# A change to a kernel

A Trainium2 kernel in raw Bass. Each change is traced through the code before it is run; then its result is given, and at the end why.

## The inputs

From the reference program:

~~~python
D_MODEL = 1024
BATCH = 1
SEQ = 512
DEPTH = 1
CHUNK = 64
Q_BLOCK = 128
ROPE_THETA = 10000.0
NORM_EPS = 1e-6
DA_HEADS = 8
DA_HEAD_DIM = 64
DA_V_DIM = 2 * DA_HEAD_DIM
DA_QK_WIDTH = DA_HEADS * 2 * DA_HEAD_DIM
DA_V_WIDTH = DA_HEADS * DA_V_DIM
ML_HEADS = 4
ML_INNER = 2 * D_MODEL
ML_HEAD_DIM = ML_INNER // ML_HEADS
ML_CONV = 4
ML_QKV_BLOCK = 4
MEM_LEN = 256
CA_HEADS = 4
CA_HEAD_DIM = D_MODEL // CA_HEADS
CA_WIDTH = CA_HEADS * CA_HEAD_DIM
N_BRANCH = 3
IN_SIZES = (DA_QK_WIDTH, DA_QK_WIDTH, DA_V_WIDTH, ML_INNER, ML_INNER, CA_WIDTH, N_BRANCH * D_MODEL)
IN_WIDTH = DA_QK_WIDTH * 2 + DA_V_WIDTH + ML_INNER * 2 + CA_WIDTH + N_BRANCH * D_MODEL
N_EXPERTS = 32
TOP_K = 4
D_FF = D_MODEL
SWIGLU_LIMIT = 7.0
SWIGLU_ALPHA = 1.702
kernel_name = 'hybrid_diffattn_mlstm_memxattn_moe_block'
~~~

The reference program's inputs, by name, type and shape:

~~~text
x: float32 [1, 512, 1024]
mem: float32 [1, 256, 1024]
attn_norm_g: float32 [1, 1024]
w_in: float32 [1, 1024, 11264]
b_gate: float32 [1, 3072]
da_q_norm_g: float32 [1, 64]
da_k_norm_g: float32 [1, 64]
da_lambda_q1: float32 [1, 64]
da_lambda_k1: float32 [1, 64]
da_lambda_q2: float32 [1, 64]
da_lambda_k2: float32 [1, 64]
da_subln_g: float32 [1, 128]
ml_conv_w: float32 [1, 4, 2048]
ml_conv_b: float32 [1, 2048]
ml_wq: float32 [1, 512, 4, 4]
ml_wk: float32 [1, 512, 4, 4]
ml_wv: float32 [1, 512, 4, 4]
ml_w_if: float32 [1, 6144, 8]
ml_b_if: float32 [1, 8]
ml_out_norm_g: float32 [1, 2048]
ml_skip: float32 [1, 2048]
mem_norm_g: float32 [1, 1024]
ca_w_kv: float32 [1, 1024, 2048]
ca_q_norm_g: float32 [1, 256]
ca_k_norm_g: float32 [1, 256]
w_branch_da: float32 [1, 1024, 1024]
w_branch_ml: float32 [1, 2048, 1024]
w_branch_ca: float32 [1, 1024, 1024]
w_out: float32 [1, 1024, 1024]
ffn_norm_g: float32 [1, 1024]
router_w: float32 [1, 1024, 32]
router_b: float32 [1, 32]
w_gate_up: float32 [1, 32, 1024, 2048]
b_gate_up: float32 [1, 32, 2048]
w_down: float32 [1, 32, 1024, 1024]
b_down: float32 [1, 32, 1024]
~~~

## The kernel

This version passes the check below. Parts that the changes do not touch are left out, as marked.

~~~python
import math
from contextlib import ExitStack
import numpy as np
import concourse.bass as bass
from concourse import mybir
F32 = mybir.dt.float32
I32 = mybir.dt.int32
R32 = mybir.dt.float32r
ALU = mybir.AluOpType
ACT = mybir.ActivationFunctionType
AX = mybir.AxisListType.X
ds = bass.ds
P = 128
D = 1024
S = 512
# ... lines 16 to 24 left out
NE, TOPK, FF = 32, 4, 1024
# ... lines 26 to 34 left out
NS = 64
# ... lines 36 to 39 left out
COLS = {}
def _cols(layout):
    at = 0
    for name, n in layout:
        COLS[name] = (at, n)
        at += n
    return at
# ... lines 47 to 59 left out
class Core:
    def __init__(self, nc, ctx, A):
        self.nc, self.ctx, self.A = nc, ctx, A
# ... lines 63 to 68 left out
        self.chains = {e: nc.alloc_semaphore(f"{e}_steps") for e in ("dve", "act", "pool")}
# ... lines 70 to 73 left out
    def rounded(self, name, t, n=None, at=0):
        n = n or int(np.prod(t.shape[1:]))
        return self.nc.alloc_sbuf_tensor_at(name, [P, n], R32, offset=self.base[t.name] + 4 * at)
    def place(self, name, n, at, dt=F32, parts=P):
        t = self.nc.alloc_sbuf_tensor_at(name, [parts, n], dt, offset=at)
        self.base[t.name] = at
        return t
    def sem(self, name):
        self.sems.append(self.nc.alloc_semaphore(name))
# ... lines 83 to 87 left out
    def col(self, name, i=0, n=1):
        at = COLS[name][0]
        return self.cols[:, at + i:at + i + n]
# ... lines 91 to 101 left out
def refill(K, sp, q, i):
    sp.dma_start(K.wraw[:, i, :], K.A["w_units"][ds(q * 4 + i, 1)].rearrange("o p n -> (o p) n")).then_inc(K.s_unit[i], 16)
# ... lines 104 to 111 left out
    nc, A = K.nc, K.A
# ... lines 113 to 119 left out
    K.s_prep_lo, K.s_tab = s_lo, s_tab
# ... lines 121 to 150 left out
    K.mem_scaled, K.mem_turned = mem_scaled, mem_turned
    K.mem_hi = lambda act, k: keep_hi(act, KT + k)
    K.mem_lo = lambda dve, k: keep_lo(dve, KT + k)
# ... lines 154 to 234 left out
def stage_da(K, ctx):
    nc, A = K.nc, K.A
    sb = lambda n, s: K.sb("da_" + n, s, ctx=ctx)
    slab, s_w = K.da_slab, K.s_daw
# ... lines 239 to 273 left out
    def _(sp):
        for i in range(4):
            refill(K, sp, 0, i)
        with sp.Fori(1, NH // 2) as hp:
            for par in range(2):
                sp.wait_ge(s_proj, (hp * 2 + (par - 1)) * TT)
                sp.dma_start(slab[par][:], A["w_qkv"][ds(hp * 2 + par, 1)].rearrange("o p k n -> (o p) k n")
                             ).then_inc(s_w[par], 16)
# ... lines 282 to 414 left out
    def _(act):
# ... lines 416 to 433 left out
        def keep_y(h):
            act.wait_ge(s_yT, START + h + 1)
            y = K.y_daT[:, h * S:(h + 1) * S] if isinstance(h, int) else K.y_daT[:, ds(h * S, S)]
# ... lines 437 to 444 left out
        def slab_hi(n, par, i):
            if i == 0:
                act.wait_ge(s_w[par], 16 if isinstance(n, int) else (n - par) * 8 + 16)
# ... lines 448 to 613 left out
def stage_ca(K, ctx):
    nc, A = K.nc, K.A
# ... lines 616 to 637 left out
    K.s_ca_x, K.s_ca_y, K.s_ca_yk = s_xu, s_y, s_yk
# ... lines 639 to 848 left out
    def _(dve):
# ... lines 850 to 882 left out
        def keep_y(n):
            for j in range(4):
                dve.wait_ge(s_y, 4 * n + j + 1)
                nc.vector.tensor_copy(K.y_caT[:, ds((4 * n + j) * S, S)], yb[j % 2][:]).then_inc(s_yk, 1)
# ... lines 887 to 914 left out
def stage_ml(K, ctx):
    nc, A = K.nc, K.A
# ... lines 917 to 962 left out
    at = {what: n for n, what in enumerate(order)}
    def user(u):
        u -= QX * 4
        return at[("x", u)] if u < NX else at[("z", (u - NX) // CT, (u - NX) % CT)]
# ... lines 967 to 972 left out
    K.s_ml_pjk, K.n_ml_pj, K.s_ml_y, K.s_ml_u = s_pjk, len(order), s_y, s_u
# ... lines 974 to 988 left out
    def _(pe):
        def slot(what):
            n = at[what]
# ... lines 992 to 1045 left out
        def scores(h, j):
            if j == 0:
                pe.wait_ge(s_pjk, at[("kq", h, CT - 1)] + 1)
# ... lines 1049 to 1140 left out
    def _(act):
        def took(what):
            if at[what] < AHEAD:
                return xb[at[what]][:]
            act.wait_ge(s_pj, at[what] + 1 - AHEAD)
            return pj[at[what] % 2][:]
# ... lines 1147 to 1230 left out
    def _(pool):
# ... lines 1232 to 1247 left out
        for h in range(MLH):
# ... lines 1249 to 1258 left out
            for c in range(CT if h + 1 < MLH else 2):
                pool.wait_ge(s_u, h * CT + c + 1)
                pool.wait_ge(s_pjk, at[("z", h, c)] + 1)
# ... lines 1262 to 1265 left out
    def _(dve):
# ... lines 1267 to 1374 left out
        dve.wait_ge(s_pjk, at[("z", MLH - 1, CT - 1)] + 1)
# ... lines 1376 to 1381 left out
def stage_mix(K, ctx):
    nc, A = K.nc, K.A
# ... lines 1384 to 1396 left out
    YDA, YCA, YML, MIX = 0, 8, 16, 32
    place = {YDA: (K.y_daT[:], K.rounded("mix_da_lo", K.y_daT), yH[:, 0:KT * S]),
             YCA: (K.y_caT[:], K.rounded("mix_ca_lo", K.y_caT), yH[:, KT * S:]),
             YML: (K.xcT[:], K.rounded("mix_ml_lo", K.xcT), yH[:]),
             MIX: (mixT[:], K.rounded("mix_lo_mix", mixT), mixH[:])}
    def tile_hi(kind, k):
        src, _, hi = place[kind]
        at = ds(k * S, S)
        nc.scalar.activation(hi[:, at], src[:, at], ACT.Copy).then_inc(s_acast, 1)
    def tile_lo(dve, kind, k):
        src, lo, hi = place[kind]
        at = ds(k * S, S)
        dve.wait_ge(s_acast, kind + k + 1)
        nc.vector.tensor_tensor(lo[:, at], src[:, at], hi[:, at].bitcast(F32),
# ... lines 1411 to 1413 left out
    wxh, wxl, wx = yH[:, 0:KT * S], place[YCA][1], K.y_caT[:]
    hn = K.place("rt_hn", TT * D, K.base[yH.name] + 4 * KT * S)[:].rearrange("p (t d) -> p t d", t=TT)
    r0 = K.base[K.xcT.name]
    rt = lambda name, at, n, dt=F32, parts=P: K.place("rt_" + name, n, r0 + 4 * at, dt, parts)
    hnT = [rt(f"hnT{i}", i * D, D) for i in range(2)]
    G = [rt(f"spots{h}", at, 8 * P, R32)[:].rearrange("p (k t r) -> p k t r", k=TOPK, t=2) for h, at in enumerate((4096, 0))]
# ... lines 1420 to 1425 left out
    K.combT, K.bdn = rt("combT", 4096, S, R32, 3 * NE), rt("bdn_split", 5120, D, R32, 3 * NE)
# ... lines 1427 to 1430 left out
    top, at8, names = (rt(n, 7040 + i * 32, TT * 8, dt)[:].rearrange("p (t m) -> p t m", t=TT) for i, (n, dt) in enumerate(
# ... lines 1432 to 1435 left out
    row, rowl, ex = (rt(n, 7856 + i * 16, 16)[:].rearrange("p (k t) -> p k t", k=TOPK)
                     for i, n in enumerate(("row", "rowl", "ex")))
    ss, rs, den, tokf = (rt(n, 7904 + i * 8, m) for i, (n, m) in enumerate(
        (("ss", TT), ("rs", TT), ("den", TT), ("tokf", TT))))
    cnt, nbk, off, lim = (rt(n, 7952 + i * 8, m, parts=NE) for i, (n, m) in enumerate(
# ... lines 1441 to 1443 left out
    keys, above, seated = (rt(n, 8056 + i * NE, NE, parts=NE) for i, n in enumerate(("keys", "above", "seated")))
    key, rank, less = (rt(n, 8152 + 8 * i, 1, parts=NE) for i, n in enumerate(("key", "rank", "less")))
    (s_wx, s_xhi, s_xlo, s_c, s_ss, s_rs, s_hn, s_hd, s_tr, s_trk, s_lg, s_ind, s_pos, s_ex, s_exd, s_rw, s_oh, s_li,
     s_first, s_nb, s_off, s_cb, s_cbT, s_b1, s_bh, s_mhi, s_mlo, s_seat, s_seated, s_rg, s_tk, s_ls, s_dh, s_dl, s_ch) = (K.sem("rt_" + n) for n in (
         "out_units", "out_units_hi", "out_units_lo", "const", "sumsq", "rstd", "hn", "hn_stored", "hnT", "hnT_kept",
         "logits", "chosen", "places", "shifted", "exp", "told", "spots", "listed", "first", "blocks", "offsets",
         "shares", "sharesT", "bias_up", "bias_hi", "moe_hi", "moe_lo", "seat", "seated", "router_gain", "told_tokens",
# ... lines 1451 to 1453 left out
    b_t = lambda a, n=2: a.unsqueeze(1).broadcast_to([P, n, NE])
    b_ke = lambda a: a.unsqueeze(3).broadcast_to([P, TOPK, 2, NE])
    H = [slice(2 * h, 2 * h + 2) for h in range(2)]
    wide4 = wide[:].rearrange("p (k t e) -> p k t e", k=TOPK, t=TT)
    share = K.rec[:].bitcast(F32).rearrange("p (t k f) -> p k t f", t=TT, k=TOPK)[:, :, :, 2]
    lb, pb = K.banks[0:3:2], K.banks[1:6:4]
    block = K.block
    @block.sync
    def _(sp):
        def pairs(q):
            for i in range(RING):
                sp.wait_ge(s_y if i % 2 else s_g, q * 2 + (i // 2 - 1))
                refill(K, sp, q + Q0, i)
        with sp.Fori(1, CA0 // RING + 1) as q:
            pairs(q)
        sp.wait_ge(s_y, KT)
        sp.dma_start(h1, A["x"].rearrange("(t p) d -> p t d", p=P)).then_inc(s_x, 16)
        with sp.Fori(CA0 // RING + 1, ML0 // RING + 1) as q:
            pairs(q)
        sp.wait_ge(s_y, 2 * KT)
        sp.dma_start(wx.rearrange("p (u n) -> p u n", u=4),
                     A["w_units"][4 * Q0 + OUT0 + 4:4 * Q0 + OUT0 + 8].rearrange("u p n -> p u n")).then_inc(s_wx, 16)
        with sp.Fori(0, 2) as it:
            for u in range(12):
                s = it * 4 + u // 3
                if u % 3 == 1:
                    sp.wait_ge(s_half, s + 1)
                else:
                    sp.wait_ge(s_y if u % 3 else s_g, s + (2 * KT + 1))
                refill(K, sp, *unit(it * 3 + (ML0 // RING + 1 + Q0), u))
        for dst, name in ((braw[0:NE, :], "b_gu"), (braw[NE:2 * NE, :], "b_gu"), (gf[:], "g_ffn"), (rw[:], "rw"),
                          (rbias[:], "rb"), (eb[:], "eb"), (tri[:], "tri"), (iota[:], "iota"),
                          (tokf[:], "tokf"), (lim[:], "lim"), (bdn[0:NE, :], "b_dn"), (bdn[NE:2 * NE, :], "b_dn"),
# ... lines 1487 to 1502 stand in the diff
            pe.wait_ge(K.s_wlo, q * 4 + (Q0 * 4 + i + 1))
            for k in range(KT):
                if ready is not None:
                    pe.wait_ge(s_asplit, ready + k + 1)
                w = slice(k * P, (k + 1) * P)
                x = slice((k0 + k) * S, (k0 + k + 1) * S)
                wl, xl = wlo[:, i, w], lo[:, x]
                nc.tensor.matmul(bank[:], whi[:, i, w], hi[:, x], start=(k0 + k == 0), stop=False)
                nc.tensor.matmul(bank[:], whi[:, i, w], xl, start=False, stop=False)
                mm = nc.tensor.matmul(bank[:], wl, hi[:, x], start=False, stop=(k0 + k == depth - 1))
            return mm
        def step(s, par, q, off, kind, depth, ready_y=None):
            pe.wait_ge(s_sg, START - 1 + s)
            mm = product(gb[par], *unit(q, off), xH, xL, 0, KT)
            mm.then_inc(s_g, 1)
            pe.wait_ge(s_m, START - 1 + s)
            _, lo, hi = place[kind]
            for n in range(depth // KT):
                r = None if ready_y is None or (depth > KT and n == 0) else ready_y + n * KT
                mm = product(yb[par], *unit(q, off + 1 + n), hi, lo, n * KT, depth, r)
                if n + 1 < depth // KT:
                    mm.then_inc(s_half, 1)
            mm.then_inc(s_y, 1)
        pe.wait_ge(K.s_ml_pjk, K.n_ml_pj)
        for i in range(2):
            step(i, i, 0, 2 * i, YDA, KT, YDA if i == 0 else None)
        with pe.Fori(1, KT // 2) as it:
            for i in range(2):
                step(it * 2 + i, i, it, 2 * i, YDA, KT)
        pe.wait_ge(s_asplit, YML)
        with pe.Fori(KT // 2, KT) as it:
            for i in range(2):
                step(it * 2 + i, i, it, 2 * i, YCA, KT)
# ... lines 1536 to 1540 left out
        def out(bank, t, j, wh, wl):
            for k in range(2):
                a = slice((2 * j + k) * S + t * P, (2 * j + k) * S + (t + 1) * P)
                w = slice(k * 512, (k + 1) * 512)
                ml = place[MIX][1][:, a]
# ... lines 1546 to 1639 left out
    def _(act):
        chain = Chain(act, K.chains["act"])
        def sigmoid(s, par, col):
            act.wait_ge(s_sg, START - 1 + s)
            chain(nc.scalar.activation(bg[par][:], K.col("b_gate", 0, 24)[:, ds(col, 1)], ACT.Copy))
# ... lines 1645 to 1658 left out
                    tile_hi(nxt, it * 2 + (i - 2 * first))
                    sigmoid(it * 2 + i, i, it * 2 + i)
                chain.restart()
        act.wait_ge(s_y, 2 * KT)
        for k in range(KT, 2 * KT):
            tile_hi(YML, k)
        with act.Fori(0, 2) as it:
            for i in range(4):
                for n in range(3):
                    unit_hi(K, act, *unit(it * 3 + (ML0 // RING + Q0), 3 * i + 2 + n))
                sigmoid(it * 4 + (2 * KT + i), i % 2, it * 4 + (2 * KT + i))
                act.wait_ge(s_add, START + KT + it * 4 + (i + 1))
                tile_hi(MIX, it * 4 + i)
            chain.restart()
        for g in range(2, 4):
            unit_hi(K, act, *unit(OUT0 // RING + Q0, g))
        act.wait_ge(s_y, 3 * KT)
        act.wait_ge(s_wx, 16)
        for u in range(4):
            w = slice(u * 1024, (u + 1) * 1024)
            nc.scalar.activation(wxh[:, w], wx[:, w], ACT.Copy).then_inc(s_xhi, 1)
        act.wait_ge(s_b1, 1)
        nc.scalar.activation(K.moe_bias[0:64, :], braw[:], ACT.Copy).then_inc(s_bh, 1)
        nc.scalar.activation(bdt[NE:2 * NE, :], bdn[NE:2 * NE, :], ACT.Copy).then_inc(s_dh, 1)
        for i in (0, 2):
            nc.scalar.activation(K.bdn[i * NE:(i + 1) * NE, :], bdn[i * NE:(i + 1) * NE, :], ACT.Copy)
        def keep_hnT(t):
            act.wait_ge(s_tr, t + 1)
            if t == 1:
                act.wait_ge(s_dl, 1)
            if t >= 2:
                act.wait_ge(s_lg, t - 1)
            for i in range(2):
# ... lines 1692 to 1698 stand in the diff
            act.wait_ge(s_h, TT + t + 1)
            nc.scalar.activation(hn[:, t, :], h1[:, t, :], ACT.Square, accum_out=ss[:, t:t + 1]).then_inc(s_ss, 1)
            if 0 < t < 3:
                keep_hnT(t - 1)
            if t < 3:
                moe_hi(t)
            if t == 2:
                keep_hnT(2)
        keep_hnT(3)
        for h in range(2):
            act.wait_ge(s_ex, h + 1)
            nc.scalar.activation(ex[:, :, H[h]], ex[:, :, H[h]], ACT.Exp).then_inc(s_exd, 1)
            if h == 0:
                moe_hi(3)
        act.wait_ge(s_cbT, 1)
        nc.scalar.activation(K.combT[:], K.banks[4][0:3 * NE, :], ACT.Copy).then_inc(s_ch, 1)
    @block.gpsimd
    def _(pool):
        for used in (s_sg, s_m, s_add):
            pool.sem_inc(used, START)
        chain = Chain(pool, K.chains["pool"])
        pool.wait_ge(s_m, START + 3 * KT)
        pool.wait_ge(s_add, START + 2 * KT)
        chain(nc.gpsimd.memset(K.moe_bias[64:P, :].bitcast(F32), 0.0))
        chain(nc.gpsimd.memset(K.moe_Xg[:], 0.0))
        pool.wait_ge(s_c, CONSTS)
        rw3 = rw[:].rearrange("p (k e) -> p k e", k=KT)
        nc.gpsimd.tensor_tensor(rw3, rw3, K.col("g_ffn", 0, KT).unsqueeze(2).broadcast_to([P, KT, NE]), ALU.mult).then_inc(s_rg, 1)
        nc.gpsimd.tensor_copy(K.moe_sel[0][:], K.moe_pick[:, 0:1].broadcast_to([P, P]))
        for t in range(TT):
            pool.wait_ge(s_ss, t + 1)
            rstd(pool, nc, chain, rs[:, t:t + 1], ss[:, t:t + 1], D, K.half[:, 0:1]).then_inc(s_rs, 1)
        pool.wait_ge(s_hd, 16 * TT)
        pool.wait_ge(s_first, 1)
        nc.gpsimd.indirect_dma_start(K.moe_Xg[:], None, K.hn_d, bass.IndirectOffsetOnAxis(ap=K.first[:, 0, 0:1], axis=0),
                                     bounds_check=S - 1, oob_is_err=False).then_inc(K.s_Xg, 16)
        pool.sem_inc(K.s_LG, 1)
# ... lines 1736 to 1743 left out
    def _(dve):
        chain = Chain(dve, K.chains["dve"])
        def combine(s, par, c, branch):
            dve.wait_ge(s_sg, START + 1 + s)
            dve.wait_ge(s_y, s + 1)
            cols = mixT[:, ds(c * S, S)]
# ... lines 1750 to 1785 left out
        def moe_lo(u):
            dve.wait_ge(s_mhi, u + 1)
            nc.vector.tensor_tensor(K.moe_lo[u][:], K.moe_raw[u][:], K.moe_hi[u][:].bitcast(F32),
# ... lines 1789 to 1844 left out
        for t in range(TT - 1):
            add(1, t)
            if t:
                moe_lo(t - 1)
# ... lines 1849 to 1869 left out
        nc.vector.scalar_tensor_tensor(keys[:], K.banks[2][0:NE, NE:2 * NE], 64.0, tie, ALU.mult, ALU.add)
        chain(nc.vector.tensor_copy(cnt[:], K.banks[2][0:NE, 0:1]))
        chain(nc.vector.scalar_tensor_tensor(key[:], cnt[:], 64.0, tiec, ALU.mult, ALU.add))
        chain(nc.vector.tensor_scalar(above[:], keys[:], key[:], None, ALU.is_gt))
        chain(nc.vector.tensor_reduce(rank[:], above[:], AX, ALU.add))
        nc.vector.tensor_scalar(seated[:], seat, rank[:], None, ALU.is_equal).then_inc(s_seat, 1)
        chain(nc.vector.tensor_scalar(less[:], rank[:], NBIG - 0.5, float(P - NS), ALU.is_gt, ALU.mult))
        nc.vector.tensor_scalar(K.orec[:].rearrange("p (b f) -> p b f", f=2)[:, :, 1], orow, less[:], None, ALU.subtract)
        chain(nc.vector.tensor_tensor(cnt[:], cnt[:], less[:], ALU.add))
        chain(nc.vector.tensor_tensor(lim[:], cnt[:].broadcast_to([NE, 3]), lim[:], ALU.is_gt))
        nc.vector.tensor_reduce(nbk[:], lim[:], AX, ALU.add).then_inc(s_nb, 1)
        chain(nc.vector.tensor_tensor(wide4, oh, b_k(b_t(eb[:], TT), TT), ALU.mult))
        chain(nc.vector.tensor_reduce(rowl, wide4, AX, ALU.add))
        chain(nc.vector.tensor_tensor(rowl, rowl, row, ALU.add))
        nc.vector.tensor_copy(K.idx[:], rowl.rearrange("p k t -> p (k t)"))
        dve.wait_ge(s_off, 1)
        chain(nc.vector.tensor_copy(off[:], K.banks[5][0:NE, 0:1]))
        chain(nc.vector.tensor_scalar(lim[:], lim[:], -float(FAR), float(FAR), ALU.mult, ALU.add))
        for b in range(3):
            chain(nc.vector.tensor_scalar(lim[:, b:b + 1], lim[:, b:b + 1], off[:], float(b), ALU.add, ALU.add))
        nc.vector.tensor_copy(K.nover[:], K.banks[5][0:1, 8:9])
        dve.wait_ge(s_seated, 1)
        nc.vector.tensor_copy(K.order[:], K.banks[6][0:1, 0:NE])
        dve.wait_ge(s_ls, 1)
        for j in range(2):
            nc.vector.tensor_copy(K.first[j * NS:(j + 1) * NS, :, 3].bitcast(F32), K.banks[7][0:NS, 0:NE])
        nc.vector.tensor_copy(into(2).bitcast(F32), K.banks[7][:, 0:NE]).then_inc(s_first, 1)
        dve.wait_ge(s_ch, 1)
        nc.vector.tensor_tensor(K.combT[2 * NE:3 * NE, :], K.banks[4][2 * NE:3 * NE, :], K.combT[2 * NE:3 * NE, :].bitcast(F32),
                                ALU.subtract)
        nc.vector.tensor_copy(K.oidx[:], lim[:])
        chain.restart()
@staged
def stage_moe(K, ctx):
# ... lines 1904 to 1910 stand in the diff
    aTh, aTl = K.place("moe_aTh", FF, b1, R32), K.place("moe_aTl", FF, b1 + 4 * FF, R32)
    aTs = K.place("moe_aTs", HF, b1)
    XTh = [K.place("moe_XTh0", KT * P, b1 + 8 * FF, R32), K.rounded("moe_XTh1", K.y_daT, KT * P, 0)]
    XTl = [K.place("moe_XTl0", KT * P, b1 + 12 * FF, R32), K.rounded("moe_XTl1", K.y_daT, KT * P, KT * P)]
    XTs = K.place("moe_XTs", KT * NS, K.base[K.y_daT.name])
    Xg, LG = K.moe_Xg, K.moe_LG
    sel = K.moe_sel
    h1 = K.h1.rearrange("p (t d) -> p t d", t=TT)
    LS, LO_list = (sb(n, [P, 4], I32) for n in ("LS", "LO"))
    share = LS[:].bitcast(F32)
    Hb, Yb, Tb = K.banks[0:4], K.banks[4:6], K.banks[6:8]
    UP, GATE = Hb[0:2], Hb[2:4]
    (s_hi, s_lo, s_use, s_LS, s_XT, s_XTh, s_XTl, s_sel, s_sg, s_cl, s_a, s_aT, s_aTh, s_aTl,
     s_ys, s_sc, s_LO, s_bd, s_h1) = (K.sem("moe_" + n) for n in (
         "unit_hi", "unit_lo", "unit_used", "list_late", "XT", "XT_hi", "XT_kept", "bias_row",
         "silu", "up_clipped", "a", "aT", "aT_hi", "aT_kept", "y", "scattered", "over_list", "bias_down", "h1"))
    CAPPED = ALPHA * LIMIT / (1.0 + math.exp(-ALPHA * LIMIT))
    DOWN = range(4, 8)
    B = 12 * NE + 4
    SPLITS = 12 * NBIG
    ORDER = (0, 1, 2, 3, 8, 9, 10, 11, 4, 5, 6, 7)
    BIG_LAST = NBIG - 1
    def count(n, pos):
        if isinstance(n, int) and n == NE:
            return 12 * NE + (pos - 4) + 1
        return n * 12 + (pos + 1)
    def nth(b, off):
        return b * 12 + off
# ... lines 1939 to 1948 stand in the diff
    def lo(dve, h, ring, pos):
        dve.wait_ge(s_hi, h + 1)
        nc.vector.tensor_tensor(LO[pos][:], RAW[pos][:], HI[ring][:].bitcast(F32), ALU.subtract).then_inc(s_lo, 1)
    def before(n, off):
        if off < 2:
            return count(n - 2, 10 + off)
        if off < 6:
            return count(n - 1, 4 + off - 2)
        if off < 10:
            return count(n, off - 6)
        return count(n, off - 2)
    def place(off):
        return (0, 1, 2, 3, 8, 9, 10, 11, 4, 5, 6, 7)[off]
    def big_hi(act, n, off):
        pos = place(off)
        free = None if isinstance(n, int) and n == 0 and off < 6 else before(n, off)
        hi(act, off % 6, pos, n * 16 + 16, free)
    def big_lo(dve, b, off):
        lo(dve, nth(b, off), off % 6, place(off))
    END = [(NE - 1, p, NE, f) for p, f in zip(range(0, 4), ((30, 2), (30, 3), (30, 8), (30, 9)))] + \
          [(NE - 1, p, NE - 1, f) for p, f in zip(range(4, 8), ((30, 10), (30, 11), (31, 0), (31, 1)))] + \
          [(NE - 1, p, NE, f) for p, f in zip(range(8, 12), ((31, 2), (31, 3), (31, 4), (31, 5)))] + \
          [(NE, p, NE, f) for p, f in zip(range(4, 8), ((31, 6), (31, 7), (31, 8), (31, 9)))]
    END0 = nth(BIG_LAST, 0) - 4
    def end_hi(act, i):
        _, pos, landings, free = END[i]
        hi(act, (END0 + i) % 6, pos, landings * 16, count(*free))
    def end_lo(dve, i):
        lo(dve, END0 + i, (END0 + i) % 6, END[i][1])
    def cut(kk, j):
        return slice(kk * FF + j * HF, kk * FF + (j + 1) * HF)
    def unit(pe, h, ring, pos, banks, xh, xl, k0, start, stop, step=1):
        pe.wait_ge(s_lo, h + 1)
        for kk in range(2):
            x = slice((k0 + kk) * P, (k0 + kk + 1) * P)
            for j in range(2):
                w = cut(kk, j)
                nc.tensor.matmul(banks[j][:], xh[:, x], HI[ring][:, w], start=start and kk == 0, stop=False)
                nc.tensor.matmul(banks[j][:], xh[:, x], LO[pos][:, w], start=False, stop=False)
                mm = nc.tensor.matmul(banks[j][:], xl[:, x], HI[ring][:, w], start=False, stop=stop and kk == 1)
        mm.then_inc(s_use, step)
# ... lines 1990 to 1996 stand in the diff
                                      stop=stop and kk == 1)
        mm.then_inc(s_use, 1)
    def xs_up(k):
        return XTs[:, k * NS:(k + 1) * NS]
    def xs_down(k):
        at = k % 4 * P + k // 4 * NS
        return aTs[:, at:at + NS]
    def bias(par, banks, j0):
        for j in range(2):
            nc.tensor.matmul(banks[j][:], sel[par][:], K.moe_bias[:, (j0 + j) * HF:(j0 + j + 1) * HF], start=True, stop=False)
    def small_bias(par, bank, j0):
        for j in range(2):
            nc.tensor.matmul(half(bank, j), sel[par][:, 0:NS].bitcast(F32),
                             K.moe_bias[:, (j0 + j) * HF:(j0 + j + 1) * HF].bitcast(F32), start=True, stop=False)
    def turn_x(pe, n):
        pe.wait_ge(s_Xg, n * 16 + 16)
        if not (isinstance(n, int) and n < 2):
            pe.wait_ge(s_ys, n * 2 - 2)
        for k in range(KT):
            mm = nc.tensor.transpose(Yb[k // 4][:, k % 4 * P:(k % 4 + 1) * P], Xg[:, k * P:(k + 1) * P], K.ident[:])
        mm.then_inc(s_XT, 1)
    def up_ready(pe, n):
        pe.wait_ge(s_XTl, n + 1)
        pe.wait_ge(s_sel, n + 1)
        if not (isinstance(n, int) and n == 0):
            pe.wait_ge(s_cl, n * 2)
    def gate_ready(pe, n):
        if not (isinstance(n, int) and n == 0):
            pe.wait_ge(s_sg, n * 2)
    def bias_down(pe, t):
        for n in range(2):
            if t:
                pe.wait_ge(s_h1, t * 2 + n - 1)
# ... lines 2030 to 2036 left out
    def first_unit(pe):
# ... lines 2038 to 2042 left out
        for w in (HI[0], LO[0]):
# ... lines 2044 to 2047 left out
        for kk in range(2):
            for j in range(2):
                mm = nc.tensor.matmul(UP[j][:], XTl[0][:, x[kk]], HI[0][:, cut(kk, j)], start=False, stop=False)
# ... lines 2051 to 2082 left out
    def silu(act, n, h, step=1):
# ... lines 2084 to 2086 left out
        nc.scalar.activation(sg[:, h * HF:(h + 1) * HF], GATE[h][:], ACT.Silu, scale=ALPHA).then_inc(s_sg, step)
    def clip(dve, n, h, step=1):
# ... lines 2089 to 2091 left out
        nc.vector.tensor_scalar(um[:, h * HF:(h + 1) * HF], UP[h][:], 1.0 - LIMIT, 1.0 + LIMIT, ALU.max,
                                ALU.min).then_inc(s_cl, step)
    def swiglu(dve, n, h, step=1):
        cols = slice(h * HF, (h + 1) * HF)
# ... lines 2096 to 2100 left out
    def keep_a_hi(act, n, h):
# ... lines 2102 to 2104 left out
        nc.scalar.activation(aTh[:, h * HF:(h + 1) * HF], Tb[h][:], ACT.Copy, scale=1.0 / ALPHA).then_inc(s_aTh, 1)
    def keep_a_lo(dve, b, h):
        dve.wait_ge(s_aTh, b * 2 + (h + 1))
        cols = slice(h * HF, (h + 1) * HF)
# ... lines 2109 to 2131 left out
    def fetch(pool, n, entries, small=0):
        rows = NS if small else P
        if not (isinstance(n, int) and n == 0):
            hold(K, pool, s_XT, n)
        entry(pool, LG, s_LG, n, entries)
        nc.gpsimd.indirect_dma_start(Xg[0:rows, :], None, K.hn_d,
                                     bass.IndirectOffsetOnAxis(ap=LG[0:rows, 0:1], axis=0),
                                     bounds_check=S - 1, oob_is_err=False).then_inc(s_Xg, 16)
    def bias_row(pool, n, par, e, free, small=0):
        rows = NS if small else P
        if free is not None:
            hold(K, pool, s_use, free)
        nc.gpsimd.tensor_copy(sel[par][:, 0:rows], K.moe_pick[:, ds(e, 1)].broadcast_to([P, rows])).then_inc(s_sel, 1)
    def late(pool, n, entries, small=0):
        rows = NS if small else P
        if not (isinstance(n, int) and n == 0):
            hold(K, pool, s_sc, n * 16)
        entry(pool, LS, s_LS, n, entries)
        hold(K, pool, s_ys, n * 2 + 2)
        nc.gpsimd.indirect_dma_start(A["out"], bass.IndirectOffsetOnAxis(ap=LS[0:rows, 0:1], axis=0), y[0:rows, :], None,
                                     bounds_check=S - 1, oob_is_err=False, compute_op=ALU.add).then_inc(s_sc, 16)
    def overflow(eng, body, ready=None):
        count_ = eng.value_load(K.nover[0:1, 0:1], min_val=0, max_val=OVER)
        with eng.If(count_ > 0):
            if ready is not None:
                ready()
            with eng.Fori(0, OVER) as i:
                body(i, NE + i)
    def pairs(eng, small, big):
        with eng.Fori(0, PAIRS - 1) as it:
            small(it * 2 + 1, it)
            big(it * 2 + 2, it + 1, False)
        small(NE - 3, PAIRS - 1)
        big(NE - 2, PAIRS, True)
    with nc.Block(no_gpsimd_drain=True) as block:
        @block.sync
# ... lines 2168 to 2174 stand in the diff
                    load(sp, here if pos in DOWN else ahead, pos)
                    if first and pos == 3:
                        sp.wait_ge(s_h1, 2 * TT)
                        sp.dma_start(A["out"].rearrange("(t p) d -> p t d", p=P), h1).then_inc(K.s_acc, 16)
            refill(0, True)
# ... lines 2180 to 2192 stand in the diff
        @block.tensor
        def _(pe):
            def big_part(n, b, first, banks, par):
                for p in range(4):
                    unit(pe, nth(b, first + p), (first + p) % 6, place(first + p), banks, XTh[par], XTl[par], 2 * p,
                         False, p == 3)
                    yield p
            def small_part(n, first, bank):
                for p in range(4):
                    small_unit(pe, first + p, n * 16 + 16, bank, xs_up, 2 * p, False, p == 3)
                    yield p
            def small(n, it):
                up_ready(pe, n)
                small_bias(1, UP[0], 0)
                for p in small_part(n, 0, UP[0]):
                    if p == 1:
                        turn_a(pe, n - 1, 0)
                        turn_a(pe, n - 1, 1)
                for p in range(4):
                    if p % 2 == 0:
                        down_ready(pe, n - 1, p // 2)
                    unit(pe, nth(it, 8 + p), (8 + p) % 6, 4 + p, Yb, aTh, aTl, 2 * p, p == 0, p == 3)
                gate_ready(pe, n)
                small_bias(1, GATE[0], 2)
                for p in small_part(n, 8, GATE[0]):
                    if p == 1:
                        turn_x(pe, n + 1)
            def big(n, b, last):
                up_ready(pe, n)
                bias(0, UP, 0)
                for p in big_part(n, b, 0, UP, 0):
                    if p == 1:
                        turn_a(pe, n - 1, 0, 2)
                down_ready(pe, n - 1, 1)
# ... lines 2227 to 2289 left out
        def _(act):
# ... lines 2291 to 2344 left out
            def item(i, n):
                base = i * 12 + B
                def item_hi(q):
                    hi(act, q % 6, ORDER[q], n * 16 + 16, base + (q - 5 if q >= 6 else 0))
# ... lines 2349 to 2351 left out
                for h in range(2):
                    act.wait_ge(s_use, base + 8)
                    act.wait_ge(s_a, START + n * 2)
                    nc.scalar.activation(sg[:, h * HF:(h + 1) * HF], GATE[h][:], ACT.Silu, scale=ALPHA).then_inc(s_sg, 1)
                for h in range(2):
                    act.wait_ge(s_aT, START + n * 2 + (h + 1))
                    act.wait_ge(s_use, base)
                    nc.scalar.activation(aTh[:, h * HF:(h + 1) * HF], Tb[h][:], ACT.Copy, scale=1.0 / ALPHA).then_inc(s_aTh, 1)
# ... lines 2360 to 2368 left out
        def _(pool):
# ... lines 2370 to 2374 left out
            listed = lambda e: K.first[:, ds(e, 1), :]
# ... lines 2376 to 2409 left out
            def item(i, n):
                e = pool.value_load(K.over_sb[0:1, ds(i * 2, 1)], min_val=0, max_val=NE - 1)
                row = pool.value_load(K.over_sb[0:1, ds(i * 2 + 1, 1)], min_val=0, max_val=NE * CAP)
                pool.dma_start(LO_list[:], K.lists[ds(row, P), :]).then_inc(s_LO, 16)
# ... lines 2414 to 2420 left out
        def _(dve):
# ... lines 2422 to 2480 left out
            def item(i, n):
                base = SPLITS + i * 12
                keep_x_lo(dve, i + NBIG, 0)
                for q in range(4):
                    lo(dve, base + q, q % 6, ORDER[q])
                for h in range(2):
                    dve.wait_ge(s_use, i * 12 + (B + 4))
                    dve.wait_ge(s_a, START + n * 2)
                    nc.vector.tensor_scalar(um[:, h * HF:(h + 1) * HF], UP[h][:], 1.0 - LIMIT, 1.0 + LIMIT, ALU.max,
                                            ALU.min).then_inc(s_cl, 1)
                for q in range(4, 8):
                    lo(dve, base + q, q % 6, ORDER[q])
# ... lines 2493 to 2496 left out
                for q in range(8, 12):
                    lo(dve, base + q, q % 6, ORDER[q])
            overflow(dve, item)
def program(nc, A):
    with ExitStack() as ctx:
        K = Core(nc, ctx, A)
        K.half = K.sb("half", [P, 16])
        K.ones = K.sb("ones", [P, P])
        K.lamv = K.sb("lamv", [P, 8])
        K.over_sb, K.nover = K.sb("over_sb", [1, OVER * 2], I32), K.sb("nover", [1, 1], I32)
        K.first = K.sb("first", [P, NE, 4], I32)
        K.s_lam = K.sem("lambda")
        K.held = nc.alloc_semaphore("pool_waits")
        K.lists = nc.dram_tensor("lists", [LROWS, 4], I32, kind="Internal").ap()
        K.over = nc.dram_tensor("over", [OVER, 2], I32, kind="Internal").ap()
        K.hn_d = nc.dram_tensor("hn_d", [S, D], F32, kind="Internal").ap()
        K.y_daT = K.sb("y_daT", [P, NH * S])
        K.h1 = K.y_daT[:]
        K.order = K.sb("order", [1, NE], I32)
        K.rec, K.orec = K.sb("rec", [P, 16 * 4], I32), K.sb("orec", [NE, 3 * 2], I32)
        K.idx, K.oidx, K.moe_LG = K.sb("idx", [P, 16], I32), K.sb("oidx", [NE, 3], I32), K.sb("moe_LG", [P, 4], I32)
        K.yda_d = nc.dram_tensor("yda_d", [P, NH * S], F32, kind="Internal").ap()
        with ExitStack() as c0:
# ... lines 2520 to 2522 left out
            K.wraw = wraw[:].rearrange("p (u n) -> p u n", u=4)
            K.wlo = K.rounded("unit_lo", wraw)[:].rearrange("p (u n) -> p u n", u=4)
            K.s_unit = [nc.alloc_semaphore(f"unit{i}") for i in range(4)]
            K.mlcols, K.s_mlcols = K.place("mlcols", MLH * 28, K.base[K.first.name]), nc.alloc_semaphore("ml_cols")
            K.s_whi, K.s_wlo, K.s_yda = (nc.alloc_semaphore(n) for n in ("unit_hi", "unit_lo", "y_da_back"))
            with ExitStack() as c1:
                K.memH, K.memL = (K.sb(n, [P, KT, M], R32, ctx=c1) for n in ("memH", "memL"))
                with ExitStack() as c2:
                    K.da_slab = [K.sb(f"da_slab{i}", [P, KT, 384], ctx=c2) for i in range(2)]
                    K.da_shi = [K.sb(f"da_slab_hi{i}", [P, KT, 384], R32, ctx=c2) for i in range(2)]
                    K.s_daw = [nc.alloc_semaphore(f"da_slab{i}") for i in range(2)]
                    K.rope = K.sb("rope", [P, TT, 64], ctx=c2)
                    K.dag = K.sb("dag", [P, 2, 64], ctx=c2)
                    K.lam = K.sb("lam", [P, 4, DH], ctx=c2)
                    K.ropeC = K.sb("ropeC", [P, TT, 2, 64], ctx=c2)
                    K.ropeS = K.sb("ropeS", [P, TT, 2, 64], ctx=c2)
                    K.da_slo = [K.rounded(f"da_slab_lo{i}", K.da_slab[i]) for i in range(2)]
                    K.s_slab_hi, K.s_slab_lo = K.sem("da_slab_hi"), K.sem("da_slab_lo")
                    K.early = c2
                    with nc.Block(no_gpsimd_drain=True) as K.block:
                        stage_prep(K)
                        stage_da(K)
                K.forget_sems()
                shared = ExitStack()
                K.block = shared.enter_context(nc.Block(no_gpsimd_drain=True))
                stage_ca(K)
            K.xcT = K.sb("xcT", [P, 16 * S], ctx=c0)
            stage_ml(K)
            K.yH, K.mixH = K.sb("yH", [P, 16 * S], R32, ctx=c0), K.sb("mixH", [P, KT * S], R32, ctx=c0)
            K.mixT, K.sg = K.sb("mixT", [P, KT * S], ctx=c0), [K.sb(f"mix_sg{i}", [P, S], ctx=c0) for i in range(2)]
            K.mix_tmp, _ = K.sb("mix_tmp", [P, S], ctx=c0), K.sb("behind_tmp", [P, 2 * FF - S], ctx=c0)
            K.moe_bias, K.moe_pick = K.place("moe_bias", 2 * FF, K.base[K.mix_tmp.name], R32), K.sb("moe_pick", [P, NE], ctx=c0)
            K.moe_sel = [K.sb(f"moe_sel{i}", [P, P], R32, ctx=c0) for i in range(2)]
            U = 4 * (FF // 2)
# ... lines 2557 to 2567 stand in the diff
            shared.close()
            K.forget_sems()
            stage_moe(K)
def layouts(x, mem, attn_norm_g, w_in, b_gate, da_q_norm_g, da_k_norm_g, da_lambda_q1, da_lambda_k1,
            da_lambda_q2, da_lambda_k2, da_subln_g, ml_conv_w, ml_conv_b, ml_wq, ml_wk, ml_wv, ml_w_if,
            ml_b_if, ml_out_norm_g, ml_skip, mem_norm_g, ca_w_kv, ca_q_norm_g, ca_k_norm_g, w_branch_da,
            w_branch_ml, w_branch_ca, w_out, ffn_norm_g, router_w, router_b, w_gate_up, b_gate_up, w_down,
            b_down):
    def col(a):
        return np.asarray(a).reshape(-1, P).T
    def slabs(w, n):
        w = np.asarray(w)
        return np.ascontiguousarray(w.reshape(w.shape[0] // P, P, -1, n).transpose(2, 1, 0, 3))
    w = np.asarray(w_in)[0]
    q, k, v, mx, mz, cq, gt = np.split(w, np.cumsum([D, D, D, MLI, MLI, D]), axis=1)
    out = {"x": np.asarray(x)[0], "mem": np.asarray(mem)[0]}
    out["cols"] = np.concatenate([
        col(attn_norm_g[0]), col(mem_norm_g[0]), col(da_subln_g[0]), col(ca_q_norm_g[0]), col(ca_k_norm_g[0]),
        col(b_gate[0]).reshape(P, 3, KT)[:, [0, 2, 1]].reshape(P, 24), col(ffn_norm_g[0])], axis=1)
    out["ident"] = np.eye(P, dtype=np.float32)
    half = DH // 2
    inv = np.float32(10000.0) ** (-(np.arange(half, dtype=np.float32) * np.float32(2.0 / DH)))
    ang = np.arange(S, dtype=np.float32)[:, None] * inv[None, :]
    rope = np.concatenate([np.cos(ang), np.sin(ang)], axis=1).astype(np.float32)
    out["rope"] = rope.reshape(TT, P, 64).transpose(1, 0, 2)
    rep = lambda a: np.broadcast_to(np.asarray(a), (P,) + np.asarray(a).shape)
    out["dag"] = np.stack([rep(da_q_norm_g[0]), rep(da_k_norm_g[0])], axis=1)
    out["lam"] = np.stack([rep(a[0]) for a in (da_lambda_q1, da_lambda_q2, da_lambda_k1, da_lambda_k2)], axis=1)
    qs, ks, vs = slabs(q, P), slabs(k, P), slabs(v, P)
    out["w_qkv"] = np.concatenate([qs, ks, vs], axis=3)
    kv = np.asarray(ca_w_kv)[0]
    pieces = lambda w: slabs(w, 512).reshape(2, P, 4, 2 * 512).transpose(0, 2, 1, 3)
    units = [np.stack([pieces(kv[:, :D]), pieces(cq), pieces(kv[:, D:])], axis=1).reshape(-1, P, KT * P),
             slabs(mx, P).reshape(-1, P, KT * P), slabs(mz, P).reshape(-1, P, KT * P)]
    wb = np.stack([np.asarray(a)[0].reshape(16, 32, 4, 4) for a in (ml_wq, ml_wk, ml_wv)])
    out["w_blocks"] = wb.reshape(3, 16, P, 4).transpose(2, 0, 1, 3)
# ... lines 2604 to 2606 left out
    full = full.reshape(3, 16, P, P)
    out["blocks_qk"] = full[0:2].transpose(3, 0, 1, 2)
    out["blocks_v"] = full[2].transpose(1, 0, 2)
    wi = np.asarray(ml_w_if)[0].reshape(3, 16, 32, 4, 8)
    wi = np.broadcast_to(wi[:, :, :, None], (3, 16, 32, 4, 4, 8)).reshape(3, 16, P, 4, 8)
# ... lines 2612 to 2618 left out
    out["mlcols"] = mc.reshape(P, 7, 4, 4).transpose(0, 2, 1, 3).reshape(P, MLH * 28)
    gs = slabs(gt, P).reshape(3, KT, P, KT, P)
    for g, w in ((0, w_branch_da), (2, w_branch_ca), (1, w_branch_ml)):
        b = slabs(w[0], P)
        b = b.reshape(KT, P, -1, KT, P).transpose(0, 2, 1, 3, 4)
        units.append(np.concatenate([gs[g][:, None], b], axis=1).reshape(-1, P, KT * P))
    units.append(slabs(w_out[0], 512).reshape(2, P, 4, 2, 512).transpose(0, 2, 1, 3, 4).reshape(8, P, KT * P))
    out["w_units"] = np.concatenate(units)
    out["g_ffn"], out["rb"] = rep(ffn_norm_g[0]), rep(router_b[0])
    out["rw"] = np.asarray(router_w)[0].reshape(KT, P, NE).transpose(1, 0, 2).reshape(P, KT * NE)
    out["eb"] = rep((np.arange(NE) * CAP).astype(np.float32))
    out["tri"] = np.triu(np.ones((P, P), np.float32), 1)
    tok = np.arange(S, dtype=np.int32).reshape(TT, P).T
    rec = np.zeros((P, TT, TOPK, 4), np.int32)
    rec[..., 0] = tok[:, :, None]
    rec[..., 1] = tok[:, :, None]
    out["rec"] = rec.reshape(P, TT * TOPK * 4)
    out["tokf"] = tok.astype(np.float32)
    out["iota"] = rep(np.arange(P, dtype=np.float32))
    orec = np.zeros((NE, 3, 2), np.int32)
    orec[..., 0] = np.arange(NE)[:, None]
    orec[..., 1] = np.arange(NE)[:, None] * CAP + P * np.arange(1, 4)
    out["orec"] = orec.reshape(NE, 6)
    out["ove"] = np.tile(np.array([[0, NE * CAP]], np.int32), (OVER, 1))
    seats = np.empty(NE, np.float32)
    seats[[i for i in range(NE) if not KINDS_OF[i]] + [i for i in range(NE) if KINDS_OF[i]]] = np.arange(NE)
    ties = NE - 1 - np.arange(NE) + (1 << 20) * (np.arange(NE) == 0)
    sort = np.zeros((NE, 2 * NE + 5), np.float32)
    sort[:, 0:NE], sort[:, NE:2 * NE], sort[:, 64], sort[:, 65] = ties, seats, ties, np.arange(NE)
    sort[:, 66:69] = np.arange(NE)[:, None] * CAP + P * np.arange(1, 4)
    out["sort"] = sort
    out["lim"] = np.tile(np.array([[P, 2 * P, 3 * P]], np.float32), (NE, 1))
    HF = FF // 2
    gu = np.asarray(w_gate_up)[0].reshape(NE, 4, 2, P, 2, FF)
    dn = np.asarray(w_down)[0].reshape(NE, 4, 2, P, D)
# ... lines 2654 to 2660 stand in the diff
    pick[np.arange(2 * NE), np.arange(2 * NE) % NE] = 1.0
    out["pick"] = pick
    fill = np.zeros((LROWS, 4), np.int32)
    fill[:, 0] = FAR
    out["fill"] = fill.reshape(P, LROWS // P * 4)
    return {k: np.ascontiguousarray(a) for k, a in out.items()}
def kernel(**inputs):
    import concourse.bacc as bacc
    from concourse.bass_utils import run_bass_kernel_spmd
    nc = bacc.Bacc("TRN2", target_bir_lowering=False, num_devices=1)
    arrays = {"in_" + n: a for n, a in layouts(**inputs).items()}
    A = {n[3:]: nc.dram_tensor(n, a.shape, mybir.dt.from_np(a.dtype), kind="ExternalInput").ap()
         for n, a in arrays.items()}
    A["out"] = nc.dram_tensor("out", (S, D), F32, kind="ExternalOutput").ap()
    program(nc, A)
    r = run_bass_kernel_spmd(nc, [arrays], core_ids=[0])
    return r.results[0]["out"].reshape(1, S, D)
~~~

## The check

Each version is built for the chip and then run in the instruction-level simulator with its race detector on. The run must end, and the outputs must be finite and agree with the reference within bounds. A version can fail by a data race, a semaphore race, a deadlock, NaN or inf, wrong values, a read of memory that it has not written, or a refusal by the build. The simulator fills memory that was never written with NaN and refuses most reads of bytes that still belong to an earlier tile.

## Change 1, to the kernel above

~~~diff
--- before.py
+++ after.py
@@ -1487,16 +1487,16 @@
                           (bdn[2 * NE:3 * NE, :], "b_dn"), (K.rec[:], "rec"),
                           (K.orec[:], "orec"), (K.moe_pick[:], "pick"), (sort[:], "sort")):
             sp.dma_start(dst, A[name]).then_inc(s_c, 16)
-        for u in range(4):
-            sp.dma_start(K.moe_raw[u][:], A["w_moe"][u]).then_inc(K.s_moew[u], 16)
+        for u in range(2):
+            sp.dma_start(K.moe_two[u][:], A["w_moe"][u]).then_inc(K.s_moew[u], 16)
         sp.dma_start(K.lists.rearrange("(p r) f -> p (r f)", p=P), A["fill"]).then_inc(K.s_fill, 16)
         sp.dma_start(K.over, A["ove"]).then_inc(K.s_fill, 16)
         for t in range(TT):
             sp.wait_ge(s_hn, t + 1)
             sp.dma_start(K.hn_d[t * P:(t + 1) * P, :], hn[:, t, :]).then_inc(s_hd, 16)
-        for u in (8, 9, 10, 11, 4, 5, 6, 7):
+        for u in (4, 5, 2, 3):
             sp.wait_ge(s_o, 2 * TT)
-            sp.dma_start(K.moe_raw[u][:], A["w_moe"][u]).then_inc(K.s_moew[u], 16)
+            sp.dma_start(K.moe_two[u][:], A["w_moe"][u]).then_inc(K.s_moew[u], 16)
     @block.tensor
     def _(pe):
         def product(bank, q, i, hi, lo, k0, depth, ready=None):
@@ -1692,7 +1692,7 @@
                 op = nc.scalar.activation(hnT[t % 2][:, i * 512:(i + 1) * 512], K.banks[4 + t % 2 * 2 + i][:], ACT.Copy)
             op.then_inc(s_trk, 1)
         def moe_hi(u):
-            act.wait_ge(K.s_moew[u], 16)
+            act.wait_ge(K.s_moew[u // 2], 16)
             act.wait_ge(s_o, TT)
             nc.scalar.activation(K.moe_hi[u][:], K.moe_raw[u][:], ACT.Copy).then_inc(s_mhi, 1)
         for t in range(TT):
@@ -1904,7 +1904,7 @@
     nc, A = K.nc, K.A
     sb = lambda n, s, dt=F32: K.sb("moe_" + n, s, dt, ctx=ctx)
     HF, U = FF // 2, 4 * (FF // 2)
-    RAW, LO, HI, s_w, s_LG, s_Xg = K.moe_raw, K.moe_lo, K.moe_hi, K.s_moew, K.s_LG, K.s_Xg
+    RAW, TWO, LO, HI, s_w, s_LG, s_Xg = K.moe_raw, K.moe_two, K.moe_lo, K.moe_hi, K.s_moew, K.s_LG, K.s_Xg
     b0, b1 = K.base[K.xcT.name] + 4 * 2 * U, K.base[K.yH.name] + 4 * KT * S
     a, y = K.place("moe_a", FF, b0), K.place("moe_y", D, b0 + 4 * FF)
     um, sg = K.place("moe_um", FF, b0 + 8 * FF), K.place("moe_sg", FF, b0 + 12 * FF)
@@ -1939,10 +1939,10 @@
     def expert(eng, n):
         return eng.value_load(K.order[0:1, ds(n, 1)], min_val=0, max_val=NE - 1)
     def load(sp, e, pos):
-        sp.dma_start(RAW[pos][:], A["w_moe"][ds(e * 12 + pos, 1)].rearrange("o p n -> (o p) n")
-                     ).then_inc(s_w[pos], 16)
+        sp.dma_start(TWO[pos // 2][:], A["w_moe"][ds(e * 6 + pos // 2, 1)].rearrange("o p n -> (o p) n")
+                     ).then_inc(s_w[pos // 2], 16)
     def hi(act, ring, pos, arrived, free):
-        act.wait_ge(s_w[pos], arrived)
+        act.wait_ge(s_w[pos // 2], arrived)
         if free is not None:
             act.wait_ge(s_use, free)
         nc.scalar.activation(HI[ring][:], RAW[pos][:], ACT.Copy).then_inc(s_hi, 1)
@@ -1990,7 +1990,7 @@
     def half(bank, j):
         return bank[j * NS:(j + 1) * NS, :]
     def small_unit(pe, pos, arrived, bank, xs, k0, start, stop):
-        pe.wait_ge(s_w[pos], arrived)
+        pe.wait_ge(s_w[pos // 2], arrived)
         for kk in range(2):
             for j in range(2):
                 mm = nc.tensor.matmul(half(bank, j), xs(k0 + kk), RAW[pos][:, cut(kk, j)], start=start and kk == 0,
@@ -2168,7 +2168,7 @@
         def _(sp):
             def refill(n, first=False):
                 here, ahead = None if first else expert(sp, n), expert(sp, n + 1)
-                for pos in range(12):
+                for pos in range(1, 12, 2):
                     if first and pos in DOWN:
                         continue
                     sp.wait_ge(s_use, count(n, pos))
@@ -2180,13 +2180,13 @@
             with sp.Fori(1, NE - 1) as n:
                 refill(n)
             here = expert(sp, NE - 1)
-            for pos in DOWN:
+            for pos in DOWN[1::2]:
                 sp.wait_ge(s_use, count(NE - 1, pos))
                 load(sp, here, pos)
             def item(i, n):
                 e = sp.value_load(K.over_sb[0:1, ds(i * 2, 1)], min_val=0, max_val=NE - 1)
                 sp.wait_ge(s_use, i * 12 + B)
-                for pos in ORDER:
+                for pos in ORDER[0::2]:
                     load(sp, e, pos)
             overflow(sp, item, lambda: sp.wait_ge(K.s_ov, 20 * 16))
             sp.wait_ge(s_sc, 16 * NE)
@@ -2557,11 +2557,12 @@
             homes = [K.base[K.xnH.name] + 4 * U * j for j in range(4)] + [K.base[K.mixH.name] + 4 * U * j for j in range(4)] + \
                     [K.base[K.y_caT.name] + 4 * U * j for j in range(2)] + [K.base[K.yH.name] + 4 * U * j for j in range(2)]
             K.moe_raw = [K.place(f"moe_raw{j}", U, at) for j, at in enumerate(homes)]
+            K.moe_two = [K.place(f"moe_two{j}", 2 * U, at) for j, at in enumerate(homes[0::2])]
             K.moe_lo = [K.rounded(f"moe_lo{j}", K.moe_raw[j]) for j in range(12)]
             homes = [K.base[wraw.name] + 4 * U * j for j in range(4)] + [K.base[K.xcT.name] + 4 * U * j for j in range(2)]
             K.moe_hi = [K.place(f"moe_hi{j}", U, at, R32) for j, at in enumerate(homes)]
             K.moe_Xg = K.place("moe_Xg", D, K.base[K.sg[0].name])
-            K.s_moew = [nc.alloc_semaphore(f"moe_unit{j}") for j in range(12)]
+            K.s_moew = [nc.alloc_semaphore(f"moe_two{j}") for j in range(6)]
             K.s_acc, K.s_fill, K.s_ov, K.s_LG, K.s_Xg = (nc.alloc_semaphore(n) for n in (
                 "moe_acc", "lists_empty", "over_listed", "moe_list", "moe_gathered"))
             stage_mix(K)
@@ -2654,7 +2655,7 @@
     moe = np.empty((NE, 3, 4, P, 2, FF), np.float32)
     for i, w in enumerate((gu[..., 1, :], dn, gu[..., 0, :])):
         moe[:, i] = w.transpose(0, 1, 3, 2, 4)
-    out["w_moe"] = moe.reshape(NE * 12, P, 4 * HF)
+    out["w_moe"] = moe.reshape(NE * 6, 2, P, 4 * HF).transpose(0, 2, 1, 3).reshape(NE * 6, P, 8 * HF)
     out["b_gu"] = np.asarray(b_gate_up)[0].reshape(NE, 2, FF)[:, ::-1].reshape(NE, 2 * FF)
     out["b_dn"] = np.asarray(b_down)[0]
     pick = np.zeros((P, NE), np.float32)
~~~

### Trace

1. The hunks, in the diff's order.
 - Mix, sync: four loads into `moe_raw[0..3]` become two into `moe_two[0..1]`. The later loads of units 8–11 and 4–7 become pairs 4, 5, 2, 3.
 - Mix, act: `moe_hi(u)` waits on `K.s_moew[u // 2]`.
 - MoE head: the name `TWO` is added.
 - `load` writes `TWO[pos // 2]` from row `e * 6 + pos // 2` and increments `s_w[pos // 2]`. `hi` waits on `s_w[pos // 2]`.
 - `small_unit` waits on `s_w[pos // 2]`.
 - `refill` walks 1, 3, 5, 7, 9, 11.
 - The tail walks `DOWN[1::2]`, and the overflow item walks `ORDER[0::2]`.
 - Placement: six `moe_two` aliases, and six semaphores instead of twelve.
 - Host layout: `w_moe` becomes `[NE*6, P, 8*HF]`.

2. Are the two halves of each pair adjacent in SBUF? `U = 4 * (FF // 2)` is 2048 floats, 8192 bytes, and `homes` steps by `4 * U`. `homes[0::2]` gives xnH+0, xnH+16384, mixH+0, mixH+16384, y_caT+0, yH+0. Each partner in `homes` lies exactly 8192 bytes above. `moe_two{j}` has 4096 floats, 16384 bytes, so it covers exactly `moe_raw[2j]` and `moe_raw[2j+1]`. No byte is touched that the twelve old tensors did not cover. No SBUF is added, since `place` takes a fixed address.

3. Do the names clash? The tensors and semaphores are both called `moe_two{j}`. The passing kernel has the tensor `K.sb(f"da_slab{i}", ...)` and the semaphore `nc.alloc_semaphore(f"da_slab{i}")` alive together, so the two kinds of name do not collide. Closed.

4. Does the host layout match? `moe` is (32, 3, 4, 128, 2, 1024), which is 384 units of [128, 2048]. `reshape(NE * 6, 2, P, 4 * HF)` pairs units 2m and 2m+1, and `.transpose(0, 2, 1, 3)` puts partition before pair member. Row p is then unit 2m row p (2048 floats) followed by unit 2m+1 row p. This agrees with step 2. For expert e, position 9, the row is 6e+4 and the second half is unit 12e+9. Both DMA sides are [128, 4096], with 16 KiB runs and 128 partitions outermost.

5. The mix prologue. Pairs 0 and 1 load where units 0–3 did, with no wait between them before or after the change, so their order against older users of xnH is unchanged. `moe_hi(0)` and `moe_hi(1)` wait on semaphore 0 at 16, and 2 and 3 on semaphore 1 at 16. `moe_lo(u)` rewrites the raw unit only after `s_mhi`, hence after the whole pair landed. The DMA page of the Trainium skill states that only the full 16 means all data landed, and 16 is what is awaited. The later pairs keep `sp.wait_ge(s_o, 2 * TT)` and cover y_caT, yH and the mixH area as before.

6. Arrival totals. Pair 0 gets one prologue load and one per `refill(0..30)`, which is 32 loads, 512. For expert n the wait is n*16+16: n=0 needs 16, n=15 needs 256, n=31 needs 512. Pair 2 (positions 4, 5) gets one prologue load, none in `refill(0, True)` because 5 is in `DOWN`, 30 from `refill(1..30)`, and one from the tail, again 32. `range(4, 8)[1::2]` is 5, 7, so pairs 2 and 3. An overflow item adds pairs 0, 1, 4, 5, 2, 3 from `ORDER[0::2]` = 0, 2, 8, 10, 4, 6, and its first waits need 33*16. The counts agree.

7. Is either half overwritten while still read? `load` for the pair follows `sp.wait_ge(s_use, count(n, pos))` at the odd position. For n=5, pair 4, the value is 5*12+10 = 70, while unit 8 completes at 69. The tensor page of the Trainium skill says matmuls start and complete in program order, so 70 implies the readers of unit 8 finished. For a split expert, `HI` is made from `RAW`, `lo` rewrites `RAW` after `s_hi`, and PE waits for `s_lo`, so ACT and DVE are behind 70 too. For a small expert PE reads `RAW` directly. Down positions at n=5 use expert 4's units at 65..68; pair 2 loads at 66 and pair 3 at 68. At n=0 pair 0 waits for 2 and pair 1 for 4. Some lines of `first_unit` are left out; the printed ones concern unit 0, before unit 1.

8. Can a semaphore increment come from the wrong load? Two positions now share one semaphore, but one DMA serves both. The next DMA on it waits for the odd use, which follows both waits, on ACT (`hi`) or on PE (`small_unit`). At most one load per semaphore is in flight, so the hazard of two DMAs sharing a semaphore in the DMA page of the Trainium skill does not arise.

9. Does the later load close a cycle? An even unit now arrives only after the old odd unit's use. For big expert n, the ring wait versus the data condition is:
 - off 0 (pos 0): ring count(n-2,10); data count(n-1,0) becomes (n-1,1).
 - off 2: ring count(n-1,4), already past (n-1,3).
 - off 4 (pos 8): ring count(n-1,6); data (n-1,8) becomes (n-1,9).
 - off 6: ring count(n,0), past (n-1,11).
 - off 8 (pos 4): ring count(n,2); data (n,4) becomes (n,5).
 - off 10: ring count(n,8), past (n,7).
 Only off 0, 4 and 8 tighten, each by one use.

10. Would PE need ACT or DVE work between those two uses? In `small`, up units 0 and 1 follow one another with only the `s_w` wait, and `turn_a` comes after p == 1. Gate units 8 and 9 likewise, with `turn_x` after p == 1. So once use (n-1,0) happens, (n-1,1) follows without ACT. The down part inside `big` is partly left out; the printed `down_ready(pe, n - 1, 1)` is reached after the up part, and `small_unit` itself waits only on `s_w`. Nothing printed puts an engine wait between down units 4 and 5.

11. The ending table. END pos 0: data after (30,1), ring (30,2). Pos 4 of expert 30: data after (30,5), ring (30,10). Pos 8: data after (30,9), ring (31,2). Final pos 4: data after (31,5), ring (31,6). Final pos 6: data after (31,7), ring (31,8). Every data condition is earlier than the ring wait already there, so the tail gains no dependency.

12. Special cases in `refill`. `if first and pos == 3` is still met, since 3 is in `range(1, 12, 2)`, so the `K.s_acc` store is still issued at the same use count. `here if pos in DOWN else ahead` is uniform within each pair: (4,5) and (6,7) are down, the rest are not. The overflow item waits `s_use >= i * 12 + B` before all six loads, as before for twelve.

13. Weighing. Addresses, layout, counts and reuse order all close. The riskiest new access is the pair DMA overwriting the even half, closed by `sp.wait_ge(s_use, count(n, pos))` at the odd position. The residue is the left-out ACT and PE order around down units 4 and 5, where nothing printed points to a cycle. The forecast is a pass.

Verdict before the run: it passes the check (chance of passing: 93 in 100).

### Result

The version read memory that it had not written, or went out of bounds.

~~~text
RuntimeError: Attempt to read data for sbuf tensor moe_raw0_5658 (id: 124) accessed memory that's potentially conflicting with
  - moe_two0_5670 (line 78, 
~~~

## Trying a fix

The message refuses a read through `moe_raw0` (id 124) because the bytes conflict with `moe_two0`; line 78 is the allocation in `place`, and the rest is cut off. The change lets `sp.dma_start(K.moe_two[u][:], ...)` write the pair, while `moe_hi(0)`, likely the first reader, takes `K.moe_raw[0][:]`, a separate allocation at the same address. The address matches, as step 2 counted, but the bytes belong to the tensor that wrote them. `moe_lo`, `hi`, `lo` and `small_unit` have the same slip for all twelve halves. A repair must read each half through the pair tensor that the DMA wrote. Making the `moe_raw` entries views of `moe_two` mends every reader at one place. `rounded` needs a tensor with a name, so the `moe_lo` aliases take their base from the pair.

~~~diff
--- before.py
+++ after.py
@@ -2557,7 +2557,7 @@
             homes = [K.base[K.xnH.name] + 4 * U * j for j in range(4)] + [K.base[K.mixH.name] + 4 * U * j for j in range(4)] + \
                     [K.base[K.y_caT.name] + 4 * U * j for j in range(2)] + [K.base[K.yH.name] + 4 * U * j for j in range(2)]
-            K.moe_raw = [K.place(f"moe_raw{j}", U, at) for j, at in enumerate(homes)]
             K.moe_two = [K.place(f"moe_two{j}", 2 * U, at) for j, at in enumerate(homes[0::2])]
-            K.moe_lo = [K.rounded(f"moe_lo{j}", K.moe_raw[j]) for j in range(12)]
+            K.moe_raw = [K.moe_two[j // 2][:, j % 2 * U:(j % 2 + 1) * U] for j in range(12)]
+            K.moe_lo = [K.rounded(f"moe_lo{j}", K.moe_two[j // 2], U, j % 2 * U) for j in range(12)]
             homes = [K.base[wraw.name] + 4 * U * j for j in range(4)] + [K.base[K.xcT.name] + 4 * U * j for j in range(2)]
             K.moe_hi = [K.place(f"moe_hi{j}", U, at, R32) for j, at in enumerate(homes)]
~~~

DMA and readers now name one tensor, and each `moe_lo` keeps its address and its 2048 floats. A half rewritten as `moe_lo` should leave the other readable, as `wraw` and `unit_lo` already alternate by unit. No space or count changes. `[:]` on a view should work, since `A["w_units"]` is sliced likewise. The remaining risk is a left-out use that needs a tensor handle, or an ordering fault hidden behind this read; neither is indicated by printed lines. Chance of passing: 87 in 100.

The patched version passed the check.

The run confirms that one pair tensor for loads and reads passes. It does not show which read was refused first, nor that an untouched program would fail on hardware: no address, byte or wait changed, so the patch only quiets the check while the program does the same as before, not run on a chip. The paired loads stay, nothing is given up, and no other printed place needs mending.

## Why change 1 failed

The rule that decides the case comes from the check's statement and the message: most reads are accepted only through the tensor under which their bytes were last written, and this one was refused. Before the change, the loads and their readers both used `moe_raw`, and each `moe_lo` was written by its subtraction and read under that same name.

The awaited 16 means that all data landed (DMA page of the Trainium skill). Only the checker objects; a chip would read the right bytes (not run).

The trace in hindsight. Step 2 counted rightly but stopped too early. It showed that "`moe_two{j}` has 4096 floats, 16384 bytes, so it covers exactly `moe_raw[2j]` and `moe_raw[2j+1]`" and did not go on to ask which tensor owns the bytes. Step 3 then asked about names only as a clash between a tensor and a semaphore. Step 5 followed the load and `moe_hi` and checked only the semaphore value.

No step asked under which tensor the bytes read as `K.moe_raw[u]` had been written. The code answers it: `place` calls `alloc_sbuf_tensor_at` each time and returns a new tensor, and after the change no printed line writes `moe_raw` at all.

The recounts of addresses, host layout, arrival totals, use counts and the ending table in steps 2, 4, 6, 7, 9 and 11 hold, and the patched version passed with them unchanged. Step 13's claim that addresses, layout, counts and reuse order "all close" covers the chip's view of memory, not the checker's ownership. Its forecast of a pass was false, and so was its choice of the riskiest new access: that was the read through `moe_raw` of bytes loaded through `moe_two`, not the pair DMA overwriting the even half.

To carry over. When a change makes a DMA write through a second tensor placed over existing ones, check that every reader of the bytes it wrote uses that tensor or a slice of it, until they are written again through another. Matching addresses and semaphores do not satisfy a simulator that tracks bytes by tensor.
